# Transformer block: sparse attention, gated MLP with seven-product blocking, per-layer gate

A Trainium2 kernel in Tile, and a series of changes to it. Each change is traced through the code, then its result is given.

The kernel runs attention, output projection, a 22-tile gated MLP and a final gate on 512 tokens, with the fp32 operands of most of its weight products split into a high and a low F32R part and multiplied as three matmuls. In the MLP the tiles from 5 on replace eight half-size block products by seven, which accumulate in shared PSUM banks; ACT copies partial sums between bank halves and into SBUF. Each of these steps is an entry made by `self.op` with an engine, `deps`, due and ready times, and the slots that it takes and frees; `products_in_order` sets the PE order and `play` issues every entry and holds the instructions that its `run` returns in program order. Most split weight pairs rotate through six "wh" tiles, the sums and some raw weights through two "wr" slots, and results through the eight PSUM banks. Tile adds the semaphores and makes a first write wait until a slot's earlier readers are done.

## The inputs

The reference program's inputs, by name, type and shape:

~~~text
x: float32 [1, 512, 1024]
p: float32 [1, 1, 512, 256]
attn_pre_g: float32 [1, 1024]
w_in: float32 [1, 1024, 2072]
cmp_pe_k: float32 [1, 32, 64]
cmp_w1_k: float32 [1, 2048, 128]
cmp_w2_k: float32 [1, 128, 64]
cmp_pe_v: float32 [1, 32, 64]
cmp_w1_v: float32 [1, 2048, 128]
cmp_w2_v: float32 [1, 128, 64]
sinks: float32 [1, 8]
w_o: float32 [1, 1024, 1024]
attn_post_g: float32 [1, 1024]
mlp_pre_g: float32 [1, 1024]
w_gate_up: float32 [1, 1024, 5632]
conv_w: float32 [1, 3, 2816]
conv_b: float32 [1, 2816]
w_down: float32 [1, 2816, 1024]
mlp_post_g: float32 [1, 1024]
w_ple: float32 [1, 256, 1024]
w_ple_gate: float32 [1, 1024, 1024]
~~~

## The kernel

This version passes the check below. Parts that the changes do not touch are left out, as marked.

~~~python
import functools
import itertools
from contextlib import contextmanager
import numpy as np
import concourse.bass as bass
import concourse.tile as tile
from concourse import mybir
F32 = mybir.dt.float32
F32R = mybir.dt.float32r
I32 = mybir.dt.int32
AF = mybir.ActivationFunctionType
ALU = mybir.AluOpType
P = 128
T = 512
D = 1024
KC = D // P
NFF = 22
NQT = T // P
HD = 64
NCMP = 32
EPS = 1e-6
BIG = 1e34
SLOPES = [float(np.float32(2.0 ** (-(h + 1) / 2.0))) for h in range(16)]
C_GPRE, C_GPOST, C_GMLP, C_GMPOST = 0, 8, 16, 24
C_CW = 32
C_CB = C_CW + 3 * NFF
C_SINK = C_CB + NFF
C_PEK = C_SINK + 8
C_PEV = C_PEK + 16
NCOL = C_PEV + 16
URGENT = -100000
FILL = 100000
LATE = 200000
SLOTS = {"u": 26, "kn": 4, "p": 6, "pt": 3, "tt": 2, "wh": 6}
YTAG = ["u"] * 17 + ["kn"] * 3 + ["p"] * 2
NB = 4
H = T // 2
HALF = [slice(h * H, (h + 1) * H) for h in range(2)]
TCARGS = dict(schedule_with_timeline_sim=True)
FILL_STEP = 650.0
WARM = 9
RATES = [0.36, 0.36, 0.9, 0.6]
BORDER = {6: .36, 7: .7, 8: .9}
SIX = 4
LAG = 6
PRE = 1
KP = 6
MP = 3
ORDER = [[(0,), (), (1, 2)], [(0,), (1, 2), ()], [(0, 1, 2), (), ()]]
STAG = ["u", "u", "u", "tt", "tt", "tt"]
TTAG = ["pt"] * 3 + ["p"] * 4 + ["u"] * 5
LAGS = [(1, 2), (2, 2)]
BLOCKED = list(range(5, NFF))
ROWS = 2048
PTAG = ["pt", "pt", "pt", "tt", "tt", "p", "p", "kn"]
LAG_US = 0.2
TT_US, STT_US, SUM_US, LOW_US, HIGH_US, ACT_US, COPY_US = 0.62, 0.7, 0.37, 1.15, 0.97, 0.53, 0.4
LOAD_US = 6.0
ISSUE_US = 0.5
AHEAD_US = 21.0
PLAIN_US, BLOCK_US = 10.9, 10.1
SUMS_AFTER, ROWS_AFTER = 0, 4
LOW_DUE = 60.0
EARLY_C = 8
ETAGS = ["mm", "mm"]
D_AT = 1
DOWN_AHEAD = 2
DOWN_SUMS = 18
DRAM_SUMS = 1
class Block:
    def __init__(self, tc, io, ctx):
        self.tc = tc
        self.nc = tc.nc
        self.io = io
        en = ctx.enter_context
        self.cp = en(tc.tile_pool(name="const", bufs=1))
        self.up = en(tc.tile_pool(name="u", bufs=1))
        self.wrp = en(tc.tile_pool(name="wr", bufs=2))
        self.rp = en(tc.tile_pool(name="rb", bufs=2))
        self.sp = en(tc.tile_pool(name="s", bufs=4))
        self.tp = en(tc.tile_pool(name="tiny", bufs=2))
        self.dp = en(tc.tile_pool(name="dram", bufs=1, space=bass.MemoryType.DRAM))
        self.pp = en(tc.tile_pool(name="ps", bufs=1, space=bass.MemoryType.PSUM))
# ... lines 84 to 95 left out
    def prio(self, base):
        tc = self.tc
        keep = tc.cur_priority
        tc.cur_priority = max(base, self.mark.get(base, base))
        yield
        self.mark[base] = tc.cur_priority
        tc.cur_priority = keep
    def nm(self, s):
        self.n += 1
        return f"{self.phase}_{s}_{self.n}"
    def u(self, shape, dtype=F32, tag="u"):
        return self.up.tile(shape, dtype, tag=tag, name=self.nm("u"), bufs=SLOTS[tag])
    def s(self, shape, dtype=F32, tag="s"):
        return self.sp.tile(shape, dtype, tag=tag, name=self.nm("s"), bufs={"s": 4, "as": 2}[tag])
    def tiny(self, shape, tag, dtype=F32, bufs=2):
        return self.tp.tile(shape, dtype, tag=tag, name=self.nm(tag), bufs=bufs)
    def ps(self, tag):
        bufs = {"mm": 2, "s": 3, "t": 2, "o": 1}[tag]
        return self.pp.tile([P, T], F32, tag=tag, name=self.nm("ps" + tag), bufs=bufs)
    ROT = ["mm", "s", "t", "mm", "s", "t", "s", "o"]
    def weight(self, src, n=1024, hi_by="act", lo="dve", tag="wh", early=False, keep=False):
        nc = self.nc
        raw = self.raw(src, n) if not early else src
        tags = tag if isinstance(tag, tuple) else (tag, tag)
        hi, lw = (self.up.tile([P, n], F32R, tag=t, name=self.nm("wh"), bufs=SLOTS[t]) for t in tags)
        if hi_by == "act":
            h = nc.scalar.activation(hi, raw, AF.Copy)
        else:
            h = nc.vector.tensor_copy(hi, raw)
        eng = nc.vector if lo == "dve" else nc.gpsimd
        l = eng.tensor_sub(lw, raw, hi.bitcast(F32))
        if keep:
            self.tc.keep_in_program_order(h)
            self.tc.keep_in_program_order(l)
        return hi, lw
    def raw(self, src, n=1024, tag="wr"):
        t = (self.wrp.tile([P, n], F32, tag="wr", name=self.nm("wr")) if tag == "wr" else self.u([P, n], F32, tag))
        self.nc.sync.dma_start(t if len(src.shape) == 2 else t.rearrange("p (c n) -> p c n", c=src.shape[1]), src)
        return t
    def mm3(self, ps, wt, off, x, start, stop, keep=False, shared=False):
# ... lines 136 to 140 left out
        r = self.pin(mm(ps, hi, x[:, 0, :], start=start, stop=False))
        if keep or self.ordered:
            self.tc.keep_in_program_order(r)
        mm(ps, lo, x[:, 0, :], start=False, stop=False)
        self.last = mm(ps, hi, x[:, 1, :], start=False, stop=stop).ins
    def pin(self, r):
        if self.pinned is not None:
            self.tc.add_manual_dep(r.ins, self.pinned.name, mybir.DependencyInfo(
                mybir.DependencyClass.NoSync, mybir.DependencyReason.DATA), reason="filler")
        return r
    def gemm_steps(self, ps, wt, xs, start=True, stop=True):
        n = len(xs)
        for i, x in enumerate(xs):
            self.mm3(ps, wt, i * P, x, start and i == 0, stop and i == n - 1)
            yield
    def gemm(self, *a, **k):
        for _ in self.gemm_steps(*a, **k):
            pass
    def fill(self, ns):
        if self.loads:
            self.loads.pop(0)()
        self.credit += ns * self.rate
        self.steps.append(self.steps[-1])
        while self.credit > 0 and self.fillers:
            self.credit -= FILL_STEP
            self.fill_step()
    def fill_step(self):
        phase, self.phase = self.phase, "fill"
        self.pinned = self.steps[max(0, len(self.steps) - 1 - LAG)]
        try:
            next(self.fillers[0])
        except StopIteration:
            self.fillers.pop(0)
        self.pinned = None
        self.phase = phase
    def drain(self, gen):
        while any(f is gen for f in self.fillers):
            self.fill_step()
    def att(self, r):
        self.steps[-1] = r.ins
        return r
    def rstd(self, acc, cname, copy=True):
        with self.prio(URGENT):
            y = self.rstd_col(acc, cname)
            return y, self.rstd_row(y, cname, copy)
    def rstd_col(self, acc, cname, tag="t", bias=None):
# ... lines 187 to 198 left out
        y = self.cp.tile([P, n], F32, name=cname + "c")
        nc.gpsimd.tensor_tensor(y, v, self.mhalf[:, 0:n], op=ALU.pow)
        return y
    def rstd_row(self, y, cname, copy=True, tag="t"):
# ... lines 203 to 210 left out
        rb = self.rp.tile([P, T], F32, tag="rb", name=cname + "b")
        nc.vector.tensor_copy(rb, pb)
        return rb
    def square_acc(self, acc, src, first, last=False, eng=None):
        nc = self.nc
        if first:
            nc.scalar.activation(acc, src, AF.Square)
        else:
            sq = self.s([P, src.shape[1]])
            nc.scalar.activation(sq, src, AF.Square)
            (eng or (nc.vector if last else nc.gpsimd)).tensor_add(acc, acc, sq)
    def load_late(self, dst, src):
        self.tc.keep_in_program_order(self.nc.sync.dma_start(dst, src))
    def move(self, dst, src):
        self.nc.sync.dma_start(dst.bitcast(F32), src.bitcast(F32))
    def consts(self):
        nc, cp = self.nc, self.cp
        self.cols = cp.tile([P, NCOL], F32, name="cols")
        nc.scalar.dma_start(self.cols, self.io["cols"])
        self.ones = cp.tile([P, 1], F32, name="ones")
        nc.gpsimd.memset(self.ones, 1.0)
        self.zero = cp.tile([P, 1], F32, name="zero")
        nc.gpsimd.memset(self.zero, 0.0)
        self.mhalf = cp.tile([P, NQT], F32, name="mhalf")
# ... lines 235 to 242 left out
        self.ident = cp.tile([P, P], F32, name="ident")
# ... lines 244 to 246 left out
    def col(self, i):
        return self.cols[:, i : i + 1]
    def bias_tables(self):
# ... lines 250 to 268 left out
        self.rowok = self.cp.tile([P, 1], F32, name="rowok")
        nc.gpsimd.affine_select(out=self.rowok, in_=self.ones, compare_op=ALU.is_ge, fill=0.0, base=-31,
                                pattern=[[0, 1]], channel_multiplier=1)
        self.nsink = self.cp.tile([P, 8], F32, name="nsink")
        nc.vector.tensor_scalar(self.nsink, self.cols[:, C_SINK : C_SINK + 8], -1.0, None, op0=ALU.mult)
        self.qscale = self.cp.tile([P, 8], F32, name="qscale")
# ... lines 275 to 293 left out
        def squares(c):
            if c == 0:
                keep(nc.scalar.activation(acc, raws[0][0], AF.Square))
            else:
                sq = self.s([P, T])
                keep(nc.scalar.activation(sq, raws[c][0], AF.Square))
                keep(nc.vector.tensor_add(acc, acc, sq))
# ... lines 301 to 317 left out
    def v_natural(self):
        self.phase = "vnatural"
        nc = self.nc
        NV = 408
# ... lines 322 to 333 left out
        self.gate = self.cp.tile([P, NQT, 24], F32, name="gate")
# ... lines 335 to 346 left out
    def proj_weight(self, f, lo="dve"):
        return self.weight(self.io["win"][f], lo=lo)
# ... lines 349 to 362 left out
    def proj_q(self, wt, f):
        t = yield from self.proj(wt, f)
        q = self.u([P, 2, T], F32R)
        self.move(q[0:64, 0, :], t[0:64, 0, :])
        self.move(q[64:128, 0, :], t[0:64, 1, :])
        self.move(q[0:64, 1, :], t[64:128, 1, :])
        self.move(q[64:128, 1, :], t[64:128, 0, :])
        self.q[f] = q
    def proj_k(self, wt, dst):
        t = yield from self.proj(wt)
        for g in range(2):
            for part in range(2):
                d = dst(g, part)
                for half in range(2):
                    self.move(d[half * 64 : half * 64 + 64, :], t[g * 64 : g * 64 + 64, part, :])
    def compress_in(self, w, c_pe):
# ... lines 379 to 384 left out
        NX = 66
# ... lines 386 to 401 left out
    def compress(self, hi, lo, w1):
        self.phase = "compress"
        nc = self.nc
        NX = 66
# ... lines 406 to 418 left out
    def compress_hidden(self, rs):
        self.phase = "compress"
        nc = self.nc
        NX = 66
# ... lines 423 to 434 left out
    def first_q(self, f):
        self.phase = "projq"
        self.ordered = True
        for _ in self.proj_q(self.proj_weight(f), f):
            pass
        self.ordered = False
    def compress_out(self, hk, hv):
        self.phase = "compressout"
        nc = self.nc
        w2 = self.cp.tile([P, 3 * HD], F32, name="w2")
# ... lines 445 to 462 left out
        self.vc = self.cp.tile([P, 2, 2, HD], F32R, name="vc")
# ... lines 464 to 468 left out
        self.pw = [self.cp.tile([P, 8 * NCMP + 2 * NCMP], F32, name=f"pw{i}") for i in range(2)]
# ... lines 470 to 493 left out
    def scale_rows(self, ap, col, gate=1.0):
        self.nc.gpsimd.tensor_scalar(ap, ap, col, gate, op0=ALU.mult, op1=ALU.mult)
    def pv(self, blocks, mix, qt):
        nc = self.nc
        po = self.ps("o")
        n = len(blocks)
        def product(i, part, start, stop):
            t, rows, v = ts[i]
            self.att(nc.tensor.matmul(po, v, t[:, part, :], start=start, stop=stop))
# ... lines 503 to 522 left out
    def score(self, ps, o, lhs, kh, kl):
        self.att(self.nc.tensor.matmul(o, lhs, kh, start=True, stop=False))
        self.att(self.nc.tensor.matmul(o, lhs, kl, start=False, stop=True))
# ... lines 526 to 573 left out
        def scores(lhs, k0, w):
            ps = self.ps("s")
            self.score(ps, ps[:, :w], lhs, kh[:, k0 : k0 + w], kl[:, k0 : k0 + w])
            return ps
        def least(dst, src, dist, r, out, start=3e38):
            nc.vector.tensor_tensor_reduce(dst, src, dist, op0=ALU.add, op1=ALU.min, scale=SLOPES[8 + 4 * g + r], scalar=start,
                                           accum_out=out)
        def soft(dst, src, dist, r, b, a=0, start=3e38):
            least(dst[:, a:], src, dist, r, nm[:, r, b : b + 1], start)
            if b == 0:
                return
            nc.scalar.activation(dst, dst, AF.Exp, bias=nm[:, r, b : b + 1], scale=-1.0,
                                 accum_out=sm[:, r, b : b + 1])
# ... lines 587 to 632 left out
    def mix_tiles(self):
        return [self.u([P, 2, T], F32R) for _ in range(2)]
# ... lines 635 to 670 left out
        def weights(fs):
            for f in fs:
                ahead.append(self.proj_weight(f, "dve" if f in (8,) else "pool"))
                yield
        def tile_filler(f):
            def gen():
                while len(ahead) < 2 and next(feed, 0) is None:
                    pass
                wt = ahead.pop(0)
                if f == 8:
                    yield from self.proj_k(wt, lambda g, part: self.ks[part][:, g, :])
                else:
                    yield from self.proj_q(wt, f)
# ... lines 684 to 692 left out
        def fetch(key, src, tag):
            t = self.u([P, D], F32, tag)
            self.load_late(t if len(src.shape) == 2 else t.rearrange("p (c n) -> p c n", c=src.shape[1]), src)
            self.raws[key] = t
# ... lines 697 to 756 left out
    def out_proj(self):
# ... lines 758 to 760 left out
        NS = 3
# ... lines 762 to 804 left out
        self.acc3 = self.norm_add(acc, "r2", C_GPOST, self.mo, self.x1, C_GMLP, self.h2, ple, 0)
    def norm_add(self, acc, cname, g, mo, x1, gain, hs, ple, c0):
        nc, tc = self.nc, self.tc
        self.phase = cname
# ... lines 809 to 847 left out
        return acc
    def norm_half(self, h, r, g, mo, x1, hs):
        nc = self.nc
        keep = self.tc.keep_in_program_order
# ... lines 852 to 876 left out
    def ple_tile(self, ple, i):
        ph, wt, e = ple
        ps = self.ps("mm" if i % 2 else "s")
        for k in range(2):
            self.mm3(ps, wt[i // 4], (i % 4 * 2 + k) * P, ph[k], k == 0, k == 1, keep=k == 0)
        self.nc.scalar.activation(e[i // 2][:, i % 2, :], ps, AF.Copy)
    def spill(self):
        self.kept = {}
        for key, ts in (("e", self.e), ("x1", self.x1)):
            self.kept[key] = []
            for i, t in enumerate(ts):
                d = self.dp.tile([P, 2, T], F32, name=f"kept_{key}{i}")
                self.load_late(d, t)
                self.kept[key].append(d)
        self.e = self.x1 = None
    def unspill(self, key, tags):
        r = []
        for d, tag in zip(self.kept[key], tags):
            t = self.u([P, 2, T], F32, tag)
            self.load_late(t, d)
            r.append(t)
        return r
    def held(self, r):
        return self.tc.keep_in_program_order(r)
    def half_sums(self, b, t, parts):
# ... lines 902 to 912 left out
    def sums_of(self, i):
        f = self.u([P, 2, T], F32, STAG[i])
        for k in range(2):
            y = self.y[2 * i + k]
            self.nc.vector.tensor_add(f[:, k, :], y[:, 0, :].bitcast(F32), y[:, 1, :].bitcast(F32))
        self.tt.append([self.u([P, 2, T], F32R, t) for t in TTAG[2 * i : 2 * i + 2]])
        for _ in self.half_sums([[f[:, k, hs] for hs in HALF] for k in range(2)], self.u([P, 4, H], F32, STAG[i]), self.tt[i]):
            pass
    def group_weights(self, c, g):
        nc = self.nc
        gd, n = self.io["gd"][c // 2], 2 * P
        a, b = (self.wrp.tile([P, 4 * n], F32, tag="wr", name=self.nm("wr")) if t == "wr" else self.u([P, 4 * n], F32, t)
# ... lines 925 to 974 left out
        def plain(js):
            src = io["down"][c : c + 2, :, js.start * P : js.stop * P].rearrange("c p n -> p c n")
            w = self.weight(self.raw(src, 2 * len(js) * P, next(self.rawtag)), 2 * len(js) * P, early=True)
            for k, ps in enumerate(banks[:2]):
                for n, j in enumerate(js):
                    self.mm3(ps, w, (k * len(js) + n) * P, self.y[j], j == 2 * KP, j == NFF - 1 and not more)
# ... lines 981 to 994 left out
    def accumulate(self, o, a):
        self.pin(self.nc.gpsimd.dma_start(o, a, accum_op=ALU.add, max_dma_last_dim=4 * ROWS))
# ... lines 997 to 1006 left out
    def down_copies(self):
        self.down_sums = [self.dp.tile([4, 3, P, 2 * P], F32, name=f"downblocks{i}") for i in range(DRAM_SUMS)]
        flat = lambda t: t.rearrange("s g p n -> s (g p n)").rearrange("s (q e) -> s q e", e=ROWS)
        self.scratch = [(flat(d), flat(self.io["gd"][i])) for i, d in enumerate(self.down_sums)]
        for d, g in self.scratch:
            for k in (2, 3, 0, 1):
                yield lambda d=d, g=g, k=k: self.load_late(d[k], g[k])
    def down_additions(self):
        for d, g in self.scratch:
            for k, a in ((2, g[0]), (3, g[2]), (0, d[3]), (1, d[0])):
                yield lambda d=d, k=k, a=a: self.accumulate(d[k], a)
    def op(self, key, engine, us, run, deps=(), due=0.0, ready=0.0, takes=(), frees=()):
        self.ops[key] = dict(engine=engine, us=us, run=run, deps=deps, due=due, ready=ready, takes=takes, frees=frees)
        return key
# ... lines 1021 to 1058 left out
    def play(self, units):
        for t, _, k in self.order(units):
            for r in self.ops[k]["run"]() or ():
                self.held(r)
    def split_ops(self, key, src, n, due, deps, tag="wh", ready=-99.0, frees=()):
        nc, w = self.nc, self.w
        def high():
            if tag == "wh":
                w[key] = [self.up.tile([P, n], F32R, tag=tag, name=self.nm("wh"), bufs=SLOTS[tag]) for _ in range(2)]
            else:
                t = self.u([P, 2 * n], F32R, tag)
                w[key] = [t[:, i * n : (i + 1) * n] for i in range(2)]
            return [nc.scalar.activation(w[key][0], src(), AF.Copy)]
        def low():
            return [nc.vector.tensor_sub(w[key][1], src(), w[key][0].bitcast(F32))]
        if tag == "wh":
            deps, self.turn = deps + self.turn, ((key, "hi"),)
        self.op((key, "hi"), "ACT", HIGH_US if n == D else ACT_US, high, deps, due - 1.6, ready, takes=(tag,))
        self.op((key, "lo"), "DVE", LOW_US if n == D else TT_US, low, ((key, "hi"),), due, frees=frees)
    def load_op(self, t, key, src, tag):
        def load():
            r = self.w[key] = (self.wrp.tile([P, src[0]], F32, tag="wr", name=self.nm("wr")) if tag == "wr"
                               else self.u([P, src[0]], F32, "u" if tag == "x" else tag))
            o = r if len(src[1].shape) == 2 else r.rearrange("p (c n) -> p c n", c=src[1].shape[1])
            return [self.nc.sync.dma_start(o, src[1])]
        self.op((key, "load"), "SP", LOAD_US - (1.5 if src[0] == T else 0), load, ready=t, takes=(tag,))
    def gate_ops(self, j, ps, deps, due, frees):
        nc, v = self.nc, {}
        w = lambda k: self.col(C_CW + 3 * j + k)
        def scaled():
            v["a"] = self.s([P, T], tag="as")
            return [nc.vector.tensor_mul(v["a"], ps(), self.r3)]
        def tap(k):
            return [nc.vector.scalar_tensor_tensor(v["c"][:, k:], v["a"][:, : T - k], w(2 - k), v["c"][:, k:], op0=ALU.mult, op1=ALU.add)]
        def begin():
            v["c"] = self.s([P, T]) if j >= EARLY_C else self.u([P, T])
            return [nc.scalar.activation(v["c"], v["a"], AF.Identity, bias=self.col(C_CB + j), scale=w(2))]
        self.op((j, "a"), "DVE", TT_US, scaled, deps + ("r3",), due - 6, takes=("as",), frees=frees)
        prev = self.op((j, "conv"), "ACT", ACT_US + .2, begin, ((j, "a"),), due - 4.5, takes=("s" if j >= EARLY_C else "c",))
        for k in (1, 2):
            prev = self.op((j, "tap", k), "DVE", STT_US, functools.partial(tap, k), (prev,), due - 3.5 + k,
                           frees=("as",) if k == 2 else ())
        self.op((j, "gelu"), "ACT", ACT_US, lambda: [nc.scalar.activation(v["c"], v["c"], AF.Gelu_apprx_tanh)], (prev,), due - .6)
        return v
    def keep_ops(self, j, up, v, deps, due, frees):
        nc = self.nc
        def high():
            self.y[j] = self.u([P, 2, T], F32R, YTAG[j])
            return [nc.scalar.activation(self.y[j][:, 0, :], v["c"], AF.Copy)]
        def low():
            y = self.y[j]
            return [nc.vector.tensor_sub(y[:, 1, :], v["c"], y[:, 0, :].bitcast(F32))]
        home = "c" if j < EARLY_C else "s"
        self.op((j, "mul"), "DVE", TT_US, lambda: [nc.vector.tensor_mul(v["c"], up(), v["c"])], deps + ((j, "gelu"),), due, frees=frees)
        self.op((j, "yhi"), "ACT", ACT_US, high, ((j, "mul"),), due + .8, takes=("u",) if j == 16 else ())
        self.op((j, "ylo"), "DVE", TT_US, low, ((j, "yhi"),), due + (LOW_DUE if home == "c" else 5), frees=(home,))
    def consume_ops(self, j, ps, tags, gate, up, due):
        v = self.gate_ops(j, lambda: ps[0], gate, due, tags[:1])
        self.keep_ops(j, lambda: ps[1], v, up, due, tags[1:])
    def plain_ops(self, j, t, cyc):
        w, io = self.w, self.io
        ps = {}
        tags = next(cyc), next(cyc)
        ends = []
        for i in range(2):
            s = t + i * PLAIN_US / 2
            wt = ((j, i), "lo")
            if (j, i) in self.given:
                w[j, i] = self.given[j, i]
                self.op(wt, "SP", 0.0, lambda: None, ready=-50.0)
            else:
                tag = ("p" if i else "wr") if j < BLOCKED[0] else "p"
                self.load_op(s - 20, (j, i, "raw"), (D, io["gu"][2 * j + i]), tag)
                self.split_ops((j, i), lambda i=i: w[j, i, "raw"], D, s, (((j, i, "raw"), "load"),), frees=(tag,))
            def products(k, i):
                if k == 0:
                    ps[i] = self.ps(tags[i])
                self.mm3(ps[i], w[j, i], k * P, self.h2[k], k == 0, k == KC - 1, keep=True)
            for k in range(KC):
                last = self.op((j, "product", i, k), "PE", PLAIN_US / 16, functools.partial(products, k, i), (wt,),
                               takes=("ps" + tags[i],) if k == 0 else (), frees=("wh",) if k == KC - 1 else ())
            ends.append(last)
        self.consume_ops(j, ps, tuple("ps" + t for t in tags), (ends[0],), (ends[1],), t + 16)
    def blocked_ops(self, j, t, cyc):
        nc, w = self.nc, self.w
        gs = self.io["gs"][BLOCKED.index(j)]
        a, b = HALF
        step = BLOCK_US / 7
        ht = self.ht
        op = lambda i: (lambda k: ht[2 * k + i // 2][:, :, HALF[i % 2]])
        x = lambda i, h: (lambda k: self.h2[2 * k + i][:, :, h])
        two = lambda r: r.rearrange("p (s n) -> p s n", s=2)
        src = lambda q: gs[q].rearrange("s p n -> p s n")
        v = {}
        n = BLOCKED.index(j)
        fresh = n < len(ETAGS)
        etag = "ps" + ETAGS[n] if fresh else "e"
        tag = next(cyc)
        def load_y():
            r = w[j, "y"] = self.u([P, D], F32, "p")
            return [nc.sync.dma_start(two(r), src(slice(0, 3, 2)))]
        def second():
            self.pinned = self.last
            self.accumulate(two(w[j, "y"]), src(slice(2, 4)))
            self.pinned = None
        self.op((j, "y"), "SP", LOAD_US, load_y, ready=t - AHEAD_US, takes=("p",))
        self.op((j, "y+"), "SWQ", 8.0, second, ((j, "y"),), ready=t - AHEAD_US)
        xtag = "x" if j < 14 else "p"
        self.load_op(t - 18, (j, "x"), (D, src(slice(0, 2))), xtag)
        xs = lambda: w[j, "x"]
        self.load_op(t + D_AT, (j, "d"), (T, gs[3]), "wr")
        self.split_ops((j, "D"), lambda: w[j, "d"], T, t + 6 * step, (((j, "d"), "load"),), "u", ready=t + 2, frees=("wr",))
        def first_sum():
            w[j, "sum"] = self.wrp.tile([P, D], F32, tag="wr", name=self.nm("wr"))
            return [nc.vector.tensor_add(w[j, "sum"][:, :T], xs()[:, :T], w[j, "y"][:, T:])]
        def second_sum():
            r = w[j, "sum"]
            return [nc.vector.tensor_add(r[:, T:], xs()[:, T:], r[:, :T])]
        self.op((j, "x0"), "DVE", TT_US, first_sum, (((j, "x"), "load"), (j, "y+")), t - 6, t - 13, takes=("wr",))
        self.op((j, "x1"), "DVE", TT_US, second_sum, ((j, "x0"),), t - 5.5)
        self.split_ops((j, "A"), xs, D, t - 3 * step, (((j, "x"), "load"), (j, "x1")), ready=t - 10, frees=(xtag,))
        self.split_ops((j, "X"), lambda: w[j, "sum"], D, t + step, ((j, "x1"),), ready=t - 6, frees=("wr",))
        self.split_ops((j, "Y"), lambda: w[j, "y"], D, t + 2 * step, ((j, "y+"),), ready=t - 4, frees=("p",))
        e = lambda: self.banks[n % len(ETAGS)]
        def product(ps, wt, first, op, begins=False, ends=False, wide=False):
            def run():
                if wide and fresh:
                    self.banks.append(self.ps(ETAGS[n]))
                if ps == "h" and begins:
                    v["h"] = self.ps(tag)
                o = dict(h=lambda: v["h"][:, a], p=lambda: e()[:, a], q=lambda: e()[:, b])[ps]()
                for k in range(4):
                    x = op(k)
                    if wide and fresh and k == 0:
                        hi, lo = (m[:, first * P : (first + 1) * P] for m in w[j, wt])
                        mm = functools.partial(nc.tensor.matmul, skip_group_check=True)
                        self.held(mm(e(), hi, x[:, None, 0, :].broadcast_to([P, 2, H]), start=True, stop=False))
                        mm(o, lo, x[:, 0, :], start=False, stop=False)
                        mm(o, hi, x[:, 1, :], start=False, stop=False)
                    else:
                        self.mm3(o, w[j, wt], (first + k) * P, x, begins and k == 0, ends and k == 3, keep=k == 0, shared=True)
            return run
        def copy(o, ps, scale=1.0):
            def run():
                if o[0] == "w" and "w" not in v:
                    v["w"] = self.s([P, T])
                to = dict(p=lambda: e()[:, a], wa=lambda: v["w"][:, a], wb=lambda: v["w"][:, b], h=lambda: v["h"][:, b])[o]()
                return [nc.scalar.activation(to, {"q": lambda: e()[:, b], "h": lambda: v["h"][:, a]}[ps](), AF.Copy, scale=scale)]
            return run
        lo = lambda n: ((j, n), "lo")
        begin = ((j, "zero"),)
        if fresh:
            self.op((j, "zero"), "SP", 0.0, lambda: None, ready=-50.0)
        else:
            self.op((j, "zero"), "ACT", COPY_US, lambda: [nc.scalar.activation(e()[:, b], self.zero.broadcast_to([P, H]), AF.Copy)],
                    due=t - 4, takes=("e",))
        for name, run, deps, c, due in (
            ("1", product("q", "A", 0, x(0, a), wide=True), (lo("A"),) + begin, copy("p", "q"), -1),
            ("2", product("p", "A", 4, x(1, a), ends=True), ((j, "copy", "1"),), None, 0),
            ("6", product("q", "X", 0, op(1)), (lo("X"), (j, "copy", "1"), ("ht", KC // 2 - 1, "lo1")), copy("wa", "q", -1.0), 3),
            ("7", product("h", "Y", 0, op(2), begins=True), (lo("Y"),), copy("h", "h"), 6),
            ("5", product("q", "Y", 4, op(0)), ((j, "copy", "6"),), copy("wb", "q", -1.0), 5),
            ("3", product("q", "X", 4, x(1, b), ends=True), ((j, "copy", "5"),), None, 0),
            ("4", product("h", "D", 0, op(3), ends=True), (lo("D"), (j, "copy", "7")), None, 0),
        ):
            self.op((j, "product", name), "PE", step, run, deps,
                    takes={"1": (etag,) if fresh else (), "7": ("ps" + tag,)}.get(name, ()),
                    frees={"2": ("wh",), "3": ("wh",), "4": ("u",), "5": ("wh",)}.get(name, ()))
            if c:
                self.op((j, "copy", name), "ACT", COPY_US, c, ((j, "product", name),), t + due * step - .3,
                        takes=("s",) if name == "6" else ())
        due = t + BLOCK_US + 8
        c = self.gate_ops(j, e, ((j, "product", "3"), (j, "product", "2")), due, ("e",))
        self.op((j, "w"), "DVE", TT_US, lambda: [nc.vector.tensor_sub(v["w"], v["w"], v["h"])],
                ((j, "product", "4"), (j, "copy", "5")), due - 2, frees=("ps" + tag,))
        self.keep_ops(j, lambda: v["w"], c, ((j, "w"),), due, ("s",))
    def half_ops(self, due):
        nc, fs, ht, ts = self.nc, self.f2, self.ht, []
        def sums(p, i):
            f = fs[p]
            b = lambda r, h: f[:, r, HALF[h]]
            if i == 0:
                ts.append(self.u([P, 4, H]))
            t = ts[p]
            if i == 0:
                q = f.rearrange("p r (h n) -> p (r h) n", h=2)
                return [nc.vector.tensor_sub(t[:, 0:3:2, :], q[:, 0:4:3, :], b(0, 1)[:, None, :].broadcast_to([P, 2, H]))]
            if i == 1:
                return [nc.vector.scalar_tensor_tensor(t[:, 1, :], t[:, 0, :], -1.0, b(1, 1), op0=ALU.mult, op1=ALU.subtract)]
            return [nc.vector.scalar_tensor_tensor(t[:, 3, :], t[:, 1, :], -1.0, b(1, 0), op0=ALU.mult, op1=ALU.subtract)]
        part = lambda p, i: ts[p][:, 2 * i : 2 * i + 2, :].rearrange("p a n -> p (a n)")
        def high(p, i):
            ht.append(self.u([P, 2, T], F32R, PTAG[2 * p + i]))
            return [nc.scalar.activation(ht[2 * p + i][:, 0, :], part(p, i), AF.Copy)]
        def low(p, i):
            o = ht[2 * p + i]
            return [nc.vector.tensor_sub(o[:, 1, :], part(p, i), o[:, 0, :].bitcast(F32))]
        prev = ()
        for p in range(KC // 2):
            t = due - 3.6 * (KC // 2 - 1 - p)
            for i in range(3):
                prev = self.op(("ht", p, i), "DVE", SUM_US if i else TT_US, functools.partial(sums, p, i), prev and (prev,), t - 3.5)
            for i in range(2):
                prev = self.op(("ht", p, f"hi{i}"), "ACT", ACT_US, functools.partial(high, p, i), (prev,), t - 2)
                self.op(("ht", p, f"lo{i}"), "DVE", TT_US, functools.partial(low, p, i), (prev,), t)
    def root_ops(self):
        nc, tc, v = self.nc, self.tc, {}
        keep = tc.keep_in_program_order
        def sums():
            v["p"] = self.ps("t")
            for tb in range(NQT):
                r = nc.tensor.matmul(v["p"][:, tb : tb + 1], self.acc3[:, tb * P : (tb + 1) * P], self.ones, start=True, stop=True)
                if tb == 0:
                    keep(r)
        def mean():
            v["v"] = self.cp.tile([P, NQT], F32, name="r3v")
            return [nc.vector.tensor_scalar(v["v"], v["p"][:, 0:NQT], 1.0 / D, EPS, op0=ALU.mult, op1=ALU.add)]
        def bias():
            self.bias4 = self.cp.tile([P, NQT], F32, name="bias4")
            return [nc.vector.tensor_scalar(self.bias4, v["v"], EPS, None, op0=ALU.mult)]
        def root():
            v["y"] = self.cp.tile([P, NQT], F32, name="r3c")
            return [nc.gpsimd.tensor_tensor(v["y"], v["v"], self.mhalf[:, 0:NQT], op=ALU.pow)]
        def rows():
            v["r"] = self.ps("t")
            for tb in range(NQT):
                r = nc.tensor.transpose(v["r"][:, tb * P : (tb + 1) * P], v["y"][:, tb : tb + 1].broadcast_to([P, P]), self.ident)
                if tb == 0:
                    keep(r)
        def out():
            self.r3 = self.rp.tile([P, T], F32, tag="rb", name="r3b")
            return [nc.vector.tensor_copy(self.r3, v["r"])]
        self.op("sums", "PE", .4, sums, (), takes=("pst",))
        self.op("mean", "DVE", .2, mean, ("sums",), -9.0, frees=("pst",))
        self.op("bias", "DVE", .1, bias, ("mean",), 200.0)
        self.op("root", "POOL", 1.0, root, ("mean",), -9.0)
        self.op("rows", "PE", .4, rows, ("root",), takes=("pst",))
        self.op("r3", "DVE", TT_US, out, ("rows",), -9.0, frees=("pst",))
    def chunkwise(self, wts, xs, tags):
        pss = [self.ps(t) for t in tags]
        for k in range(KC):
            self.split_mm(pss, wts, k, xs[k], slice(0, T))
        return pss
    def split_mm(self, pss, wts, k, x, ts):
# ... lines 1303 to 1310 left out
    def mlp_up(self):
# ... lines 1312 to 1314 left out
        self.tt = []
        self.ht = []
        pss = self.chunkwise(self.upw, self.h2, ("s", "mm", "s", "mm"))
        self.spill()
        self.given = {(NB // 2, 0): self.weight(io["gu"][NB], keep=True)}
        cyc = itertools.cycle(["s", "o", "t", "t", "s", "s"])
        self.banks = []
        self.ops, self.w, self.turn = {}, {}, ()
        at, t = {}, 0.0
        for j in range(NB // 2, NFF):
            at[j] = t
            t += BLOCK_US if j in BLOCKED else PLAIN_US
        self.root_ops()
        for j in range(NB // 2, NFF):
            (self.blocked_ops if j in BLOCKED else self.plain_ops)(j, at[j], cyc)
        for k in range(NB // 2):
            self.consume_ops(k, pss[2 * k : 2 * k + 2], ("pss", "psmm"), (), (), 13.0 + k)
        self.half_ops(at[BLOCKED[0]] - 3)
        self.products_in_order()
        for n in range(DOWN_AHEAD):
            self.load_op(t - 9 + 2 * n, ("down", n, "raw"), (D, io["down"][2 * MP][:, n * D : (n + 1) * D]), "wr")
            self.split_ops(("down", n), lambda n=n: self.w["down", n, "raw"], D, t + 5.4 * n - 1, ((("down", n, "raw"), "load"),), frees=("wr",))
        copies, adds = self.down_copies(), self.down_additions()
        def add():
            self.pinned = self.last
            next(adds)()
            self.pinned = None
        for i in range(4 * DRAM_SUMS):
            self.op(("copy", i), "SP", 5.0, lambda: next(copies)(), ready=at[DOWN_SUMS] + 10 + i * .5)
            self.op(("add", i), "SWQ", 5.0, add, (("copy", i),), ready=at[DOWN_SUMS] + 10.2 + 5 * i)
        self.play(dict(wh=[0.0] * 2, u=[0.0] * 2, x=[0.0] * 2, e=[], c=[0.0] * 4, s=[0.0] * 4, wr=[-9.0] * 2, p=[-9.0, -9.0, 1.0, 1.0], pss=[0.0], pso=[0.0],
                       pst=[0.0] * 2, psmm=[], **{"as": [0.0] * 2}))
    def products_in_order(self):
        keys = [k for k, o in self.ops.items() if o["engine"] == "PE"]
        first = NB // 2
        for j in BLOCKED:
            part = {n: (j, "product", n) for n in "1234567"}
            n = keys.index(part["1"])
            keys[n : n + 7] = [part[k] for k in ("267534" if j + 1 in BLOCKED else "267543")]
            keys.insert(keys.index((j - 1, "product", "3")) if j - 1 in BLOCKED else n - 2, part["1"])
        for name, k in (("sums", SUMS_AFTER), ("rows", ROWS_AFTER)):
            keys.remove(name)
            keys.insert(keys.index((first, "product", 0, k)), name)
        self.ops = {k: self.ops[k] for k in keys + [k for k in self.ops if k not in keys]}
    def mlp_down(self):
        self.phase = "mlpdown"
        nc, io = self.nc, self.io
        acc = self.s([P, T])
        yo = [self.u([P, 2, T]) for _ in range(4)]
        ks = [range(0, 8), range(8, 16), range(16, NFF)]
        self.pgw = []
        self.rawtag = itertools.cycle(["wr", "wr", "kn"])
        for c in range(2 * MP, KC - 1):
            m = yo[c // 2][:, c % 2, :]
            ps = self.ps("mm")
            for n, k in enumerate(ks):
                wt = self.w.get(("down", n)) or self.weight(io["down"][c][:, k.start * P : k.stop * P], len(k) * P)
                self.gemm(ps, wt, [self.y[j] for j in k], k.start == 0, k.stop == NFF)
                self.sums_of(n)
            nc.vector.tensor_copy(m, ps)
            self.square_acc(acc, m, True)
        for c in range(0, 2 * MP, 2):
            self.pair_of_tiles(c, yo[c // 2], acc)
        c = KC - 1
        keep = self.tc.keep_in_program_order
        wts = []
        for k, t in zip(ks, ("wr", "wr", "tt")):
            n = len(k) * P
            wts.append(self.weight(self.raw(io["down"][c][:, k.start * P : k.stop * P], n, t), n, early=True))
        for n, tag in enumerate((("u", "u"), ("pt", "pt"), ("kn", "tt"))):
            self.pgw.append(self.weight(io["wpg"][n], tag=tag))
        raw = self.raw(io["wpg"][3])
        self.e = self.unspill("e", ["pt", "u", "u", "u"])
        def last(h, js, ps):
            for j in js:
                self.mm3(ps, wts[j // 8], j % 8 * P, self.y[j][:, :, HALF[h]], j == 0, j == NFF - 1, keep=True)
        def out(h, ps):
            m = yo[c // 2][:, c % 2, HALF[h]]
            sq = self.s([P, H])
            keep(nc.scalar.activation(sq, ps, AF.Square))
            keep(nc.vector.tensor_copy(m, ps))
            a = acc[:, HALF[h]]
            keep(nc.vector.tensor_add(a, a, sq))
            return a
# ... lines 1399 to 1403 left out
        last(1, range(5, 10), ps1)
        r = self.rstd_row(y, "r4a", copy=False)
        self.pgw.append(self.weight(raw, early=True, keep=True))
        last(1, range(10, NFF), ps1)
        self.phase = "norm"
        self.x2 = []
        run = lambda gen, n: [next(gen, None) for _ in range(n)]
        first = self.norm_half(0, r, C_GMPOST, yo, self.x1, self.x2)
        run(first, 4)
        a1 = out(1, ps1)
        self.pss = [self.ps(t) for t in ("s", "s", "s", "mm")]
        run(first, 1)
        self.gate_half(0, range(0, 3))
        y = self.rstd_col(a1, "r4b", bias=self.bias4[:, 2:4])
        run(first, 2)
        self.gate_half(0, range(3, 5))
        r = self.rstd_row(y, "r4b", copy=False, tag="o")
        run(first, 2)
        second = self.norm_half(1, r, C_GMPOST, yo, self.x1, self.x2)
        run(second, KC + 1)
        self.gate_half(0, range(5, KC))
        self.gate_half(1, range(KC))
    def gate_half(self, h, cs):
        for k in cs:
            self.split_mm(self.pss, self.pgw, k, self.x2[k], HALF[h])
    def ple_gate(self):
        self.phase = "plegate"
        nc, io = self.nc, self.io
        ahead = {c: self.weight(io["wpg"][c], keep=True) for c in (NB, NB + 1)}
        for c in range(KC - 1):
            if c < NB:
                ps = self.pss[c]
            else:
                wt = ahead.get(c) or self.weight(io["wpg"][c])
                ps = self.ps(self.ROT[(c + 1) % 8])
                self.gemm(ps, wt, self.x2)
            self.gated(c, ps, slice(0, T))
        c = KC - 1
        wt = self.weight(io["wpg"][c])
        for h in range(2):
            ps = self.ps(self.ROT[(c + 1 + h) % 8])[:, HALF[h]]
# ... lines 1445 to 1447 left out
    def gated(self, c, ps, ts):
# ... lines 1449 to 1453 left out
        o = self.s([P, n])
        nc.vector.tensor_add(o, s, self.x1[c // 2][:, c % 2, ts])
        nc.sync.dma_start(self.io["out"][c * P : (c + 1) * P, ts], o)
    def run(self):
        self.consts()
        self.attention()
        self.tc.cur_priority = LATE
        self.out_proj()
        self.mlp_up()
        self.mlp_down()
        self.ple_gate()
def build(tc, io):
    from contextlib import ExitStack
    with ExitStack() as ctx:
        Block(tc, io, ctx).run()
def tiles(w):
    k, f = w.shape
    return np.ascontiguousarray(w.reshape(k // P, P, f // P, P).transpose(2, 1, 0, 3).reshape(f // P, P, k))
# ... lines 1472 to 1500 left out
def kernel(**inputs):
# ... lines 1502 to 1506 left out
    for name, a in data.items():
        arrays[f"in_{name}_dram"] = a
        io[name] = nc.dram_tensor(f"in_{name}_dram", a.shape, mybir.dt.from_np(a.dtype), kind="ExternalInput").ap()
    io["out"] = nc.dram_tensor("out_0_dram", (D, T), F32, kind="ExternalOutput").ap()
# ... lines 1511 to 1515 left out
~~~

## The check

Each version is built for the chip and then run in the instruction-level simulator with its race detector on. The run must end, and the outputs must be finite and agree with the reference within bounds. A version can fail by a data race (a PSUM bank conflict among them), a semaphore race, a deadlock, NaN or inf, wrong values, a read of memory that it has not written, or a refusal by the build. The simulator fills memory that was never written with NaN and refuses most reads of bytes that still belong to an earlier tile. Tile gives a tile its slot at its first write; tiles of one tag take their slots in the order in which the code first writes them, while other ready work may be reordered; a deadlock over slots is found when the kernel is built.

## Change 1, to the kernel above

This one passes the check and is taken as given; some later changes start from it.

~~~diff
--- before.py
+++ after.py
@@ -63,8 +63,7 @@
 LOW_DUE = 60.0
 EARLY_C = 8
 ETAGS = ["mm", "mm"]
-D_AT = 1
-DOWN_AHEAD = 2
+D_AT = 2
 DOWN_SUMS = 18
 DRAM_SUMS = 1
 class Block:
@@ -1223,7 +1222,7 @@
         ):
             self.op((j, "product", name), "PE", step, run, deps,
                     takes={"1": (etag,) if fresh else (), "7": ("ps" + tag,)}.get(name, ()),
-                    frees={"2": ("wh",), "3": ("wh",), "4": ("u",), "5": ("wh",)}.get(name, ()))
+                    frees={"2": ("wh",), "3": ("wh",), "4": ("u",), "7": ("wh",)}.get(name, ()))
             if c:
                 self.op((j, "copy", name), "ACT", COPY_US, c, ((j, "product", name),), t + due * step - .3,
                         takes=("s",) if name == "6" else ())
@@ -1331,9 +1330,6 @@
             self.consume_ops(k, pss[2 * k : 2 * k + 2], ("pss", "psmm"), (), (), 13.0 + k)
         self.half_ops(at[BLOCKED[0]] - 3)
         self.products_in_order()
-        for n in range(DOWN_AHEAD):
-            self.load_op(t - 9 + 2 * n, ("down", n, "raw"), (D, io["down"][2 * MP][:, n * D : (n + 1) * D]), "wr")
-            self.split_ops(("down", n), lambda n=n: self.w["down", n, "raw"], D, t + 5.4 * n - 1, ((("down", n, "raw"), "load"),), frees=("wr",))
         copies, adds = self.down_copies(), self.down_additions()
         def add():
             self.pinned = self.last
@@ -1368,7 +1364,7 @@
             m = yo[c // 2][:, c % 2, :]
             ps = self.ps("mm")
             for n, k in enumerate(ks):
-                wt = self.w.get(("down", n)) or self.weight(io["down"][c][:, k.start * P : k.stop * P], len(k) * P)
+                wt = self.weight(io["down"][c][:, k.start * P : k.stop * P], len(k) * P)
                 self.gemm(ps, wt, [self.y[j] for j in k], k.start == 0, k.stop == NFF)
                 self.sums_of(n)
             nc.vector.tensor_copy(m, ps)
~~~

## Change 2, on top of change 1

~~~diff
--- before.py
+++ after.py
@@ -1166,20 +1166,20 @@
         self.load_op(t - 18, (j, "x"), (D, src(slice(0, 2))), xtag)
         xs = lambda: w[j, "x"]
         self.load_op(t + D_AT, (j, "d"), (T, gs[3]), "wr")
-        self.split_ops((j, "D"), lambda: w[j, "d"], T, t + 6 * step, (((j, "d"), "load"),), "u", ready=t + 2, frees=("wr",))
+        self.split_ops((j, "D"), lambda: w[j, "d"], T, t + 8 * step, (((j, "d"), "load"),), "u", ready=t + 3, frees=("wr",))
         def first_sum():
             w[j, "sum"] = self.wrp.tile([P, D], F32, tag="wr", name=self.nm("wr"))
             return [nc.vector.tensor_add(w[j, "sum"][:, :T], xs()[:, :T], w[j, "y"][:, T:])]
         def second_sum():
             r = w[j, "sum"]
             return [nc.vector.tensor_add(r[:, T:], xs()[:, T:], r[:, :T])]
-        self.op((j, "x0"), "DVE", TT_US, first_sum, (((j, "x"), "load"), (j, "y+")), t - 6, t - 13, takes=("wr",))
-        self.op((j, "x1"), "DVE", TT_US, second_sum, ((j, "x0"),), t - 5.5)
-        self.split_ops((j, "A"), xs, D, t - 3 * step, (((j, "x"), "load"), (j, "x1")), ready=t - 10, frees=(xtag,))
-        self.split_ops((j, "X"), lambda: w[j, "sum"], D, t + step, ((j, "x1"),), ready=t - 6, frees=("wr",))
-        self.split_ops((j, "Y"), lambda: w[j, "y"], D, t + 2 * step, ((j, "y+"),), ready=t - 4, frees=("p",))
+        self.op((j, "x0"), "DVE", TT_US, first_sum, (((j, "x"), "load"), (j, "y+")), t - 1, t - 10, takes=("wr",))
+        self.op((j, "x1"), "DVE", TT_US, second_sum, ((j, "x0"),), t - .5)
+        self.split_ops((j, "A"), xs, D, t, (((j, "x"), "load"), (j, "x1")), ready=t - 8, frees=(xtag,))
+        self.split_ops((j, "X"), lambda: w[j, "sum"], D, t + 2 * step, ((j, "x1"),), ready=t - 5, frees=("wr",))
+        self.split_ops((j, "Y"), lambda: w[j, "y"], D, t + 4 * step, ((j, "y+"),), ready=t - 3, frees=("p",))
         e = lambda: self.banks[n % len(ETAGS)]
-        def product(ps, wt, first, op, begins=False, ends=False, wide=False):
+        def product(ps, wt, first, op, begins=False, ends=False, wide=None):
             def run():
                 if wide and fresh:
                     self.banks.append(self.ps(ETAGS[n]))
@@ -1191,7 +1191,7 @@
                     if wide and fresh and k == 0:
                         hi, lo = (m[:, first * P : (first + 1) * P] for m in w[j, wt])
                         mm = functools.partial(nc.tensor.matmul, skip_group_check=True)
-                        self.held(mm(e(), hi, x[:, None, 0, :].broadcast_to([P, 2, H]), start=True, stop=False))
+                        self.held(mm(e(), hi, wide[:, 0, :], start=True, stop=False))
                         mm(o, lo, x[:, 0, :], start=False, stop=False)
                         mm(o, hi, x[:, 1, :], start=False, stop=False)
                     else:
@@ -1210,13 +1210,13 @@
             self.op((j, "zero"), "SP", 0.0, lambda: None, ready=-50.0)
         else:
             self.op((j, "zero"), "ACT", COPY_US, lambda: [nc.scalar.activation(e()[:, b], self.zero.broadcast_to([P, H]), AF.Copy)],
-                    due=t - 4, takes=("e",))
+                    due=t - 2, takes=("e",))
         for name, run, deps, c, due in (
-            ("1", product("q", "A", 0, x(0, a), wide=True), (lo("A"),) + begin, copy("p", "q"), -1),
+            ("1", product("q", "A", 0, x(0, a), wide=self.h2[0]), (lo("A"),) + begin, copy("p", "q"), 2),
+            ("6", product("q", "X", 0, op(1)), (lo("X"), (j, "copy", "1"), ("ht", KC // 2 - 1, "lo1")), copy("wa", "q", -1.0), 4),
             ("2", product("p", "A", 4, x(1, a), ends=True), ((j, "copy", "1"),), None, 0),
-            ("6", product("q", "X", 0, op(1)), (lo("X"), (j, "copy", "1"), ("ht", KC // 2 - 1, "lo1")), copy("wa", "q", -1.0), 3),
-            ("7", product("h", "Y", 0, op(2), begins=True), (lo("Y"),), copy("h", "h"), 6),
-            ("5", product("q", "Y", 4, op(0)), ((j, "copy", "6"),), copy("wb", "q", -1.0), 5),
+            ("5", product("q", "Y", 4, op(0)), (lo("Y"), (j, "copy", "6")), copy("wb", "q", -1.0), 6),
+            ("7", product("h", "Y", 0, op(2), begins=True), (), copy("h", "h"), 8),
             ("3", product("q", "X", 4, x(1, b), ends=True), ((j, "copy", "5"),), None, 0),
             ("4", product("h", "D", 0, op(3), ends=True), (lo("D"), (j, "copy", "7")), None, 0),
         ):
@@ -1344,10 +1344,12 @@
         keys = [k for k, o in self.ops.items() if o["engine"] == "PE"]
         first = NB // 2
         for j in BLOCKED:
-            part = {n: (j, "product", n) for n in "1234567"}
-            n = keys.index(part["1"])
-            keys[n : n + 7] = [part[k] for k in ("267534" if j + 1 in BLOCKED else "267543")]
-            keys.insert(keys.index((j - 1, "product", "3")) if j - 1 in BLOCKED else n - 2, part["1"])
+            n = keys.index((j, "product", "1"))
+            keys.pop(n)
+            if j - 1 in BLOCKED:
+                keys.insert(keys.index((j - 1, "product", "4")), (j, "product", "1"))
+            else:
+                keys.insert(n - 2, (j, "product", "1"))
         for name, k in (("sums", SUMS_AFTER), ("rows", ROWS_AFTER)):
             keys.remove(name)
             keys.insert(keys.index((first, "product", 0, k)), name)
~~~

The change retimes the blocked operations, takes the product order from the reordered table, puts the next "1" before "4", and feeds the wide matmul `self.h2[0]` instead of a broadcast half. Two things are to be checked: whether the wide matmul puts `A` times `x(0, a)` into the `b` half of `e()`, and whether the "wh" releases at "2", "3" and "7" follow each pair's last reader.

For tiles 5 and 6 `fresh` holds, so `e()` is a new bank of 512 columns and `o` is `e()[:, b]`, columns 256 to 511. At k = 0, `x` is `self.h2[0][:, :, a]`, tokens 0 to 255. The held matmul now streams `wide[:, 0, :]`, all 512 tokens of `self.h2[0]`, into `e()`, so column n receives token n. The `b` half gets the high part of `A` times tokens 256 to 511. The next two matmuls add `lo` by `x[:, 0, :]` and `hi` by `x[:, 1, :]` to `o`, both of tokens 0 to 255, and the chunks k = 1 to 3 also use tokens 0 to 255.

The `b` half therefore mixes two token ranges. `copy("p", "q")` spreads it over the `a` half, and products "6", "2", "5" and "3" accumulate on top.

On "wh", the PE order is "6", "2", "5", "7", "3": `A` is last read by "2", `Y` by "7", `X` by "3", so those releases are true. Gate and up values of two tiles are finite but wrong.

Verdict: it gives wrong values.

Result: the version gave wrong values.

~~~text
output 0 (1, 512, 1024): relative error 2.145e-01 (under 2e-2 is asked for); farthest at (0, 264, 859): 35.41071319580078 for 10.253302574157715
~~~

## Change 3, to the kernel above

~~~diff
--- before.py
+++ after.py
@@ -1348,10 +1348,12 @@
         keys = [k for k, o in self.ops.items() if o["engine"] == "PE"]
         first = NB // 2
         for j in BLOCKED:
-            part = {n: (j, "product", n) for n in "1234567"}
-            n = keys.index(part["1"])
-            keys[n : n + 7] = [part[k] for k in ("267534" if j + 1 in BLOCKED else "267543")]
-            keys.insert(keys.index((j - 1, "product", "3")) if j - 1 in BLOCKED else n - 2, part["1"])
+            n = keys.index((j, "product", "1"))
+            keys.pop(n)
+            if j - 1 in BLOCKED:
+                keys.insert(keys.index((j - 1, "product", "4")), (j, "product", "1"))
+            else:
+                keys.insert(n - 2, (j, "product", "1"))
         for name, k in (("sums", SUMS_AFTER), ("rows", ROWS_AFTER)):
             keys.remove(name)
             keys.insert(keys.index((first, "product", 0, k)), name)
~~~

The change makes `products_in_order` keep the table's order for each blocked tile and insert the next tile's product "1" before "4" rather than before "3". Two things are to be checked: whether the moved "1" and the last tile's "3" before "4" leave no cycle over "wh", "wr" or PSUM slots, and whether every product stays in the list once, after the products and copies it needs.

With "1" moved, PE runs "2", "6", "7", "5", "3", the next "1", "4". Pairs of "wh" are freed at their last readers: `A` at "2", `Y` at "5", `X` at "3"; the next `A` takes the pair of "2". Its sum takes a "wr" slot, returned by the `X` low that "6" waits for, or by the `D` low, whose "u" an earlier tile's "4" frees. The next "zero" takes the bank that `a` of tile j-1 frees. "3" waits for copy "5" and takes no slot; the last tile's "4" behind it needs `lo("D")` and copy "7". No wait runs from the next "1" back to "4", so no circle closes.

`keys.pop(n)` removes one entry and exactly one `keys.insert` returns it; for tile 5 that is before the last two products of tile 4. In this loop only "1" keys move, so tile j-1's "4" is found. "2" and "6" still follow "1", "5" follows "6", "3" follows "5" and "4" follows "7", which covers each copy's product.

Verdict: it passes the check.

Result: the version passed the check.

## Change 4, on top of change 1

~~~diff
--- before.py
+++ after.py
@@ -63,7 +63,7 @@
 LOW_DUE = 60.0
 EARLY_C = 8
 ETAGS = ["mm", "mm"]
-D_AT = 2
+D_AT = 1
 DOWN_SUMS = 18
 DRAM_SUMS = 1
 class Block:
@@ -1173,11 +1173,11 @@
         def second_sum():
             r = w[j, "sum"]
             return [nc.vector.tensor_add(r[:, T:], xs()[:, T:], r[:, :T])]
-        self.op((j, "x0"), "DVE", TT_US, first_sum, (((j, "x"), "load"), (j, "y+")), t - 6, t - 13, takes=("wr",))
-        self.op((j, "x1"), "DVE", TT_US, second_sum, ((j, "x0"),), t - 5.5)
-        self.split_ops((j, "A"), xs, D, t - 3 * step, (((j, "x"), "load"), (j, "x1")), ready=t - 10, frees=(xtag,))
-        self.split_ops((j, "X"), lambda: w[j, "sum"], D, t + step, ((j, "x1"),), ready=t - 6, frees=("wr",))
-        self.split_ops((j, "Y"), lambda: w[j, "y"], D, t + 2 * step, ((j, "y+"),), ready=t - 4, frees=("p",))
+        self.op((j, "x0"), "DVE", TT_US, first_sum, (((j, "x"), "load"), (j, "y+")), t - 1, t - 10, takes=("wr",))
+        self.op((j, "x1"), "DVE", TT_US, second_sum, ((j, "x0"),), t - .5)
+        self.split_ops((j, "A"), xs, D, t, (((j, "x"), "load"), (j, "x1")), ready=t - 8, frees=(xtag,))
+        self.split_ops((j, "X"), lambda: w[j, "sum"], D, t + 2 * step, ((j, "x1"),), ready=t - 5, frees=("wr",))
+        self.split_ops((j, "Y"), lambda: w[j, "y"], D, t + 4 * step, ((j, "y+"),), ready=t - 3, frees=("p",))
         e = lambda: self.banks[n % len(ETAGS)]
         def product(ps, wt, first, op, begins=False, ends=False, wide=False):
             def run():
@@ -1222,7 +1222,7 @@
         ):
             self.op((j, "product", name), "PE", step, run, deps,
                     takes={"1": (etag,) if fresh else (), "7": ("ps" + tag,)}.get(name, ()),
-                    frees={"2": ("wh",), "3": ("wh",), "4": ("u",), "7": ("wh",)}.get(name, ()))
+                    frees={"2": ("wh",), "3": ("wh",), "4": ("u",), "5": ("wh",)}.get(name, ()))
             if c:
                 self.op((j, "copy", name), "ACT", COPY_US, c, ((j, "product", name),), t + due * step - .3,
                         takes=("s",) if name == "6" else ())
~~~

The change returns `D_AT` to 1 and the `Y` pair's "wh" release to product "5", and gives the sums and the `A`, `X` and `Y` splits later times. Two things are to be checked: whether product "5" is the last reader of `w[j, "Y"]`, and whether "x0", "x1" and `A` can finish for a "1" placed before the previous "3" without a slot that only later products free.

Each tile's products are laid out as "267534", or "267543" for tile 21, so "7" precedes "5" on PE. Of the products, those two alone name `w[j, "Y"]`, with first 0 and first 4. "5" is the last reader and the release follows both.

The next "1" stands behind "5" and before "3". Its `x0` takes a "wr" slot, returned by the `X` low that "6" waits for, or by the `D` low, whose "u" an earlier tile's "4" frees. `x1` writes the other half of the same `w[j, "sum"]` and takes nothing. "wh" holds three pairs, and the next `A` takes the one freed by "2", four places ahead. The loaded operands sit in "x" or "p" slots, which earlier `A` and `Y` lows return, and "1" and "7" of those tiles waited for these. None of this needs "3" or "4" of the tile before.

The later numbers are due and ready times. The deps tuples are unchanged, and "1" still names `lo("A")`, so PE waits for the pair instead of reading it early.

Verdict: it passes the check.

Result: the version passed the check.
